# A change to a kernel

A Trainium2 kernel in Tile. Each change is traced through the code before it is run; then its result is given, and at the end why.

## The inputs

From the reference program:

~~~python
D_MODEL = 1024
BATCH = 1
SEQ = 512
DEPTH = 2
DEC_BATCH = 1
DEC_SEQ = 64
PAST_LEN = 512
CHUNK = 64
Q_BLOCK = 128
N_AB_LAYERS = (DEPTH + 1) // 2
N_SB_LAYERS = DEPTH // 2
N_SUB = 3
DN_HEADS = 8
DN_DK = 64
DN_DV = 64
DN_WIDTH = DN_HEADS * DN_DK
DN_CONV = 4
SC_WIDTH = D_MODEL // 2
SC_CONV = 3
AB_PROJ = 3 * DN_WIDTH + DN_HEADS * DN_DV + 2 * DN_HEADS + 3 * SC_WIDTH
AB_OUT = DN_HEADS * DN_DV + SC_WIDTH
SB_HEADS = 16
SB_DH = D_MODEL // SB_HEADS
SB_WIDTH = SB_HEADS * SB_DH
D_FF = 2816
NORM_EPS = 1e-6
kernel_name = 'hybrid_gdn_shortconv_stickbreak_stream_step'
~~~

The reference program's inputs, by name, type and shape:

~~~text
x_prompt: float32 [1, 512, 1024]
x_sample: float32 [1, 64, 1024]
c_prompt: float32 [1, 1024]
c_sample: float32 [1, 1024]
state_delta: float32 [1, 1, 8, 64, 64]
state_qkv_conv: float32 [1, 1, 3, 1536]
state_sconv: float32 [1, 1, 2, 512]
cache_k: float32 [1, 1, 16, 512, 64]
cache_v: float32 [1, 1, 16, 512, 64]
norm_g: float32 [2, 3, 1024]
ada_w: float32 [2, 1024, 9216]
ada_b: float32 [2, 9216]
ff_w_in: float32 [2, 2, 1024, 5632]
ff_w_out: float32 [2, 2, 2816, 1024]
ab_w_in: float32 [1, 1024, 3600]
ab_conv_qkv: float32 [1, 4, 1536]
dn_A_log: float32 [1, 8]
dn_dt_bias: float32 [1, 8]
dn_norm_g: float32 [1, 64]
sc_conv: float32 [1, 3, 512]
ab_w_out: float32 [1, 1024, 1024]
sb_w_qkv: float32 [1, 1024, 3072]
sb_w_out: float32 [1, 1024, 1024]
final_g: float32 [1024]
~~~

## The kernel

This version passes the check below. Parts that the changes do not touch are left out, as marked.

~~~python
from contextlib import ExitStack
import concourse.bass as bass
import concourse.tile as tile
from concourse import mybir
from concourse._compat import with_exitstack
import concourse._compat as _compat
def _warn_once_fixed(msg, *args, **kwargs):
    kwargs.pop("level", None)
    pass
_compat.warn_once_per_call_stack = _warn_once_fixed
_compat.log.warn_once_per_call_stack = _warn_once_fixed
try:
# ... lines 13 to 21 left out
OP = mybir.AluOpType
AX = mybir.AxisListType
P = 128
NT = 576
# ... lines 26 to 28 left out
D = 1024
FF = 2816
CHUNKS = ((0, 8), (8, 8), (16, 6))
EPS = 1e-6
LOV = (2, 5)
AHEAD = 3
LAG = 2
# ... lines 36 to 41 stand in the diff
        n = max(1, len(tiles) // 2)
        out.append([tiles[:n], tiles[n:]] if len(tiles) > 1 else [tiles])
    def ffn(f):
        for j0, nj in CHUNKS:
# ... lines 46 to 48 left out
            for ms in outs(nj):
# ... lines 50 to 70 left out
    for ks in SBO:
        for ms in outs(len(ks)):
# ... lines 73 to 75 left out
MIX0 = [("ab", "k0"), ("q0", "v0"), ("k1", "q1"), ("v1", "z0"), ("C0", "x0"), ("k2", "q2"), ("v2", "z1"), ("B0", "z2"),
        ("C1", "x1"), ("k3", "q3"), ("v3", "z3"), ("C2", "x2"), ("B1", "B2"), ("C3", "x3"), ("B3",)]
# ... lines 78 to 81 left out
def blocks(gr):
    return sum(len(t[2]) for t in gr)
def outs(nk):
    n = 2 if nk > 4 else (4 if nk > 2 else 8)
    return [tuple(range(m, m + n)) for m in range(0, 8, n)]
class Model:
# ... lines 88 to 135 stand in the diff
    def __getattr__(self, op):
        real = getattr(self.eng, op)
        def call(*args, **kw):
# ... lines 139 to 146 stand in the diff
    def cost(self, op, out, ins):
        n = Model.size(out)
        ps = any(str(x.space) == bass.MemoryType.PSUM for x in ins + [out])
# ... lines 150 to 175 stand in the diff
    def tile(self, shape, dt, name, bufs=None):
        kw = {"bufs": bufs} if bufs else {}
# ... lines 178 to 186 stand in the diff
    def clock(self):
        return self.m.t["PE"]
    def spawn(self, gen, at=0.0):
        t = [at, gen, False]
        self.tasks.append(t)
        return t
    def _step(self, t):
        self.running = True
        try:
            t[0] = next(t[1])
        except StopIteration:
            t[2] = True
            self.tasks.remove(t)
        self.running = False
    def tick(self):
        if self.running:
# ... lines 203 to 209 stand in the diff
        self.until(lambda: t[2])
# ... lines 211 to 224 stand in the diff
        for g, gr in enumerate(pr):
            grans.append((i, g))
            offs[i, g] = off
            off += P * blocks(gr) * P
    base = Ring(M, ctx.enter_context(tc.tile_pool(name="base", bufs=1)), 1)
# ... lines 230 to 235 stand in the diff
                                            ("PE", nc.tensor)))
    def dma(out, in_, eng="SP"):
        (nc.sync if eng == "SP" else nc.scalar).dma_start(out, in_)
        outs, ins = ([x] if hasattr(x.tensor, "bufs") else [] for x in (out, in_))
# ... lines 240 to 246 stand in the diff
    cm = base.tile([P, 6, P], F32, name="cm")
    XH = base.tile([P, 8, NT], F32R, name="XH")
    XL = base.tile([P, 8, NT], F32R, name="XL")
    mod = base.tile([P, 2, 9, 8, 2], F32, name="mod")
    ones = base.tile([P, P], F32, name="ones")
    V.memset(ones, 1.0)
    dma(small, a["small"])
    ident, Ule, Lgt, Ulb, Lgb, vis = (cm[:, i, :] for i in range(6))
    sm = {}
    c0 = 0
    for n, sh in SMALL:
# ... lines 258 to 265 left out
        sm[n] = v
# ... lines 267 to 340 left out
        ps = {}
# ... lines 342 to 370 left out
        for c1, c2 in ((0.703952253 * 2.38924456, -0.703952253), (1.5 * (1 + d), -0.5 * (1 + d))):
# ... lines 372 to 388 left out
        ps = psum.tile([P, 288], F32, name="a")
        T.matmul(ps, ones, acc[half], start=True, stop=False)
# ... lines 391 to 422 left out
        for c0, c1, g in GROUPS[half]:
# ... lines 424 to 431 left out
    def ada_tile(pool, cb, l, j, kt):
        w = aw.pop((l, j * 8 + kt))
        for g in range(2):
            jk = pool.tile([P, D], BF, name="jk")
            V.scalar_tensor_tensor(jk, w, 1.0, cb[:, g, :], op0=OP.mult, op1=OP.mult,
                                   accum_out=mod[:, l, j, kt, g:g + 1])
# ... lines 438 to 463 left out
        dma(cb, bass.AP(tensor=a["c"].tensor, offset=a["c"].offset, ap=[[0, P], [D, 2], [1, D]]))
# ... lines 465 to 522 left out
    def mixer0(pool, task, npool):
# ... lines 524 to 527 left out
        LgbR = pool.tile([P, P], F32R, name="LgbR")
# ... lines 529 to 532 left out
        gs = pool.tile([P, 2, 4], F32, name="gs")
        cst = pool.tile([P, 12, 2, 3], F32, name="cst")
        sst = pool.tile([P, 4, 2, 2], F32, name="sst")
        prev = {}
        gdn_tasks = []
        def ab_task(ab):
# ... lines 539 to 578 left out
            A.activation(EG, pg, AF.Exp)
            for i, src in enumerate((beta, EG[:, 0], EG[:, 1])):
                for h in range(2):
                    G.tensor_copy(B9[:, i, :, h:8:2].rearrange("p a n -> p n a"),
                                  src[:, 0:4, h::2])
                    r = slice(h * 64, h * 64 + 64)
                    G.tensor_copy(B9[r, i, :, 8], src[r, 4, h::2])
            for i, src in enumerate((gh, gl)):
                for h in range(2):
                    r = slice(h * 64, h * 64 + 64)
                    G.tensor_copy(gs[r, i], src[r, 4, h::2].bitcast(F32))
            S.spawn(decay_task(0))
        def raw_evac(i, raw, half, ps):
            if half == 0:
                G.memset(raw[:, 0:3], 0.0)
                G.tensor_copy(raw[:, 515:518], sm["sconv_qkv"][:, i])
                A.activation(raw[:, 3:291], ps, AF.Copy)
            else:
                A.activation(raw[:, 291:515], ps[:, 0:224], AF.Copy)
                A.activation(raw[:, 518:582], ps[:, 224:288], AF.Copy)
        def conv(raw, out, w, taps, n):
# ... lines 600 to 606 stand in the diff
                yield S.clock + 300.0
            lock.add(k)
        xs = x.rearrange("p a b -> p (a b)")
        def own(p, name, shape, at):
            if p != 2:
                return pool.tile(shape, F32, name=name, bufs=2)
            n = shape[1] * (shape[2] if len(shape) > 2 else 1)
            v = xs[:, at:at + n]
# ... lines 615 to 621 stand in the diff
                    c = 2 * p + h
                    V.tensor_scalar(rh[:, n], Ule, gh[:, n, c:c + 1].bitcast(F32), None, op0=OP.mult)
                    V.tensor_scalar(rl[:, n], Ule, gl[:, n, c:c + 1].bitcast(F32), None, op0=OP.mult)
                yield M.ready(rh, rl)
                pd = psum.tile([P, 4, P], F32, name="a")
                T.matmul(pd, LgtR, rh, start=True, stop=False)
                T.matmul(pd, LgtR, rl, start=False, stop=True)
                DM[h] = own(p, f"DM{h}", [P, 4, P], 3334 + 512 * h)
                A.activation(DM[h], pd, AF.Exp)
# ... lines 631 to 643 stand in the diff
            nv = own(p, "nv", [P, 4, P], 2822)
            ssq = pool.tile([P, 18], F32, name="ssq")
            sq = t2k(P, 4 * P).rearrange("p (n t) -> p n t", t=P)
            pk = psum.tile([P, 4, P], F32, name="a")
            for n in range(4):
                T.transpose(pk[:, n, :], kq[:, 0, n * P:(n + 1) * P], ident)
            A.activation(ktok, pk, AF.Copy)
            V.tensor_mul(sq, ktok, ktok)
            V.tensor_reduce(ssq[:, 0:8], sq.rearrange("p n (h d) -> p n h d", h=2), axis=AX.X, op=OP.add)
            yield S.clock + 300.0
            pq = psum.tile([P, 4, P], F32, name="a")
            for n in range(4):
                T.transpose(pq[:, n, :], kq[:, 1, n * P:(n + 1) * P], ident)
            sq = t2k(P, 4 * P).rearrange("p (n t) -> p n t", t=P)
            A.activation(sq, pq, AF.Square)
            V.tensor_reduce(ssq[:, 9:17], sq.rearrange("p n (h d) -> p n h d", h=2), axis=AX.X, op=OP.add)
            pt = psum.tile([P, 3, 64], F32, name="a")
            for h, r in enumerate(hs):
# ... lines 662 to 669 stand in the diff
            V.tensor_scalar(ssq, ssq, EPS, None, op0=OP.add)
            rsqrt(ssq, rs, tt)
            nrm = pool.tile([P, 9], F32, name="nrm")
            V.tensor_mul(nrm, ssq[:, 0:9], rs[:, 0:9])
            sc = pool.tile([P, 6, 9], F32, name="sc", bufs=3)
            be, eg, ege = (B9[:, i, p, :] for i in range(3))
            rk, rq = rs[:, 0:9], rs[:, 9:18]
            V.tensor_mul(sc[:, 1], be, rk)
            V.scalar_tensor_tensor(sc[:, 0], sc[:, 1], -1.0, rk, op0=OP.mult, op1=OP.mult)
            V.tensor_mul(sc[:, 2], rk, ege)
            V.tensor_scalar(sc[:, 3], rq, 0.125, None, op0=OP.mult)
            V.tensor_mul(sc[:, 4], sc[:, 3], eg)
            V.tensor_scalar(sc[:, 5], eg, -1.0, None, op0=OP.mult)
            c1, c3, c4, c5, c6, neg = (sc[:, i] for i in range(6))
            yield S.clock + 300.0
            pv = psum.tile([P, 4, P], F32, name="a")
            for n in range(4):
                T.transpose(pv[:, n, :], vt[:, n * P:(n + 1) * P], ident)
            V.tensor_mul(nv.rearrange("p n (h d) -> p (n h) d", h=2), pv.rearrange("p n (h d) -> p (n h) d", h=2),
                         nrm[:, 0:8].unsqueeze(2).to_broadcast([P, 8, 64]))
            V.tensor_scalar(stok[:, 2], stok[:, 2], nrm[:, 8:9], None, op0=OP.mult)
            k3 = ktok.rearrange("p n (h d) -> p (n h) d", h=2)
            G.tensor_mul(k3, k3, c4[:, 0:8].unsqueeze(2).to_broadcast([P, 8, 64]))
            G.tensor_scalar(stok[:, 0], stok[:, 0], c4[:, 8:9], None, op0=OP.mult)
# ... lines 694 to 700 stand in the diff
                    pk = psum.tile([P, 2, 2, P], F32, name="a")
                    for i in range(2):
                        n = n0 + i
                        T.matmul(pk[:, i], kq[hs[h], 0, n * P:(n + 1) * P], kq[hs[h], 0:2, n * P:(n + 1) * P],
                                 start=True, stop=True)
                    for i in range(2):
                        n = n0 + i
                        ci = 2 * n + h
                        V.scalar_tensor_tensor(nat[:, h * 4 + n], pk[:, i, 0], c1[:, ci:ci + 1], DM[h][:, n],
                                               op0=OP.mult, op1=OP.mult)
# ... lines 711 to 819 stand in the diff
            h0, h1 = hs
            yield from take("chunk")
            zst = pool.tile([P, 64], F32, name="zst")
            dma(zst, a["sdelta"][:, p])
            dst = pool.tile([P, 2, 64], F32, name="dst")
            yield M.ready(nat, zst)
            ot = pool.tile([P, 9, 64], F32, name="ot")
            u_s = pool.tile([P, 64], F32, name="us")
            x_s = pool.tile([P, 64], F32, name="xs")
            ps1 = psum.tile([P, 2, 64], F32, name="a")
            for r in hs:
                T.matmul(ps1[r, 0], kq[r, 0, SOFF:CV], zst[r], start=True, stop=True)
                T.matmul(ps1[r, 1], kq[r, 1, SOFF:CV], zst[r], start=True, stop=True)
            V.scalar_tensor_tensor(x_s, ps1[:, 0], neg[:, 8:9], stok[:, 2], op0=OP.mult, op1=OP.add)
            A.activation(ot[:, 8], ps1[:, 1], AF.Copy, scale=c6[:, 8:9])
            Sb = pool.tile([P, P], F32, name="Sb", bufs=2)
            for n in range(4):
                xr = pool.tile([P, 2, 64], F32, name="xr")
                cs = slice(n * P, (n + 1) * P)
                if n:
                    pa = psum.tile([P, 2, 64], F32, name="a")
                    T.matmul(pa, kq[:, 0, cs], Sb, start=True, stop=True)
                    for h in range(2):
                        ci = 2 * n + h
                        V.scalar_tensor_tensor(xr[:, h], pa[:, h], neg[:, ci:ci + 1], nv[:, n, h * 64:h * 64 + 64],
                                               op0=OP.mult, op1=OP.add)
                    pb = psum.tile([P, 2, 64], F32, name="a")
                    T.matmul(pb, kq[:, 1, cs], Sb, start=True, stop=True)
                    for h in range(2):
# ... lines 849 to 854 stand in the diff
                    T.matmul(pu[:, h], nat[:, h * 4 + n], xv[:, h], start=True, stop=True)
                if n == 0:
                    T.matmul(pu[:, 2], nat[:, 8], x_s, start=True, stop=True)
                uu = pool.tile([P, 2, 64], F32, name="uu")
                for h in range(2):
                    ci = 2 * n + h
# ... lines 861 to 867 stand in the diff
                    Sn = pool.tile([P, P], F32, name="Sb", bufs=2)
                    G.memset(Sn[h0, h1], 0.0)
                    G.memset(Sn[h1, h0], 0.0)
                for h, r in enumerate(hs):
                    dst_ap = Sn[r, r] if n < 3 else dst[r, 0]
                    if n:
                        V.scalar_tensor_tensor(dst_ap, Sb[r, r], EG[r, 2, n, 2 * p + h:2 * p + h + 1], pn[r, r],
                                               op0=OP.mult, op1=OP.add)
                    else:
                        V.tensor_copy(dst_ap, pn[r, r])
# ... lines 878 to 883 stand in the diff
                        V.scalar_tensor_tensor(ot[:, ci], po[:, h], c5[:, ci:ci + 1], ot[:, ci], op0=OP.mult, op1=OP.add)
# ... lines 885 to 891 stand in the diff
                        T.matmul(pz[r], stok[r, 0], u_s[r], start=True, stop=True)
                    for h, r in enumerate(hs):
                        V.scalar_tensor_tensor(dst[r, 1], zst[r], EG[r, 2, 4, 2 * p + h:2 * p + h + 1], pz[r],
# ... lines 895 to 897 left out
                yield M.ready(Sb) if n < 3 else S.clock
            dma(o["delta"][:, :, p], dst)
            so = t2k(P, 576).rearrange("p (n t) -> p n t", t=64)
# ... lines 901 to 907 left out
            V.tensor_mul(ot, ot, ro.unsqueeze(2).to_broadcast([P, 9, 64]))
            while p not in zdone:
                yield S.clock + 2000.0
            yield M.ready(ot)
            pt = psum.tile([P, 4, P], F32, name="a")
            for n in range(4):
                T.transpose(pt[:, n, :], ot[:, 2 * n:2 * n + 2], ident)
            V.scalar_tensor_tensor(sy[:, p, 0:NPR], pt.rearrange("p n t -> p (n t)"), sm["dn_g"], sy[:, p, 0:NPR],
                                   op0=OP.mult, op1=OP.mult)
# ... lines 917 to 920 left out
            V.scalar_tensor_tensor(sy[:, p, NPR:NT], pt, sm["dn_g"], sy[:, p, NPR:NT], op0=OP.mult, op1=OP.mult)
        zdone = set()
        raws, conv_in = {}, {}
        def evac_for(names):
            def evac(g, half, ps):
# ... lines 926 to 928 left out
                if nm == "ab":
                    if half == 0:
                        prev["ab"] = pool.tile([P, RAW], F32, name="raw", bufs=4)
                    A.activation(prev["ab"][:64, t0:t1], ps[:64], AF.Copy)
                    if half == 1:
                        prev["abt"] = S.spawn(ab_task(prev["ab"]))
                    return
                i = int(i)
                if c in "kqv":
                    if half == 0:
                        if c == "k":
                            if i == 3:
                                S.until(lambda: len(gdn_tasks) > 0 and gdn_tasks[0][2])
                            if i:
                                S.spawn(decay_task(i))
                            KQ[i] = own(i, "kq", [P, 2, CV], 0)
                        if c == "v":
                            VT[i] = pool.tile([P, RAW], F32, name="raw", bufs=4)[:, :CV]
# ... lines 947 to 949 left out
                    if half == 1:
                        raw = raws.pop(nm)
                        out = {"k": lambda: KQ[i][:, 0], "q": lambda: KQ[i][:, 1], "v": lambda: VT[i]}[c]()
                        G.tensor_copy(cst[:, ti, 0], raw[:, 512:515])
                        G.tensor_copy(cst[:, ti, 1], raw[:, 579:582])
# ... lines 955 to 965 stand in the diff
                        zdone.add(i)
                elif c == "B":
                    if half == 0:
                        bt = pool.tile([P, RAW], F32, name="raw", bufs=4)[:, :NT]
                        conv_in["B", i] = bt
                    A.activation(conv_in["B", i][:, t0:t1], ps, AF.Copy)
                    if half == 1:
                        V.tensor_mul(sy[:, 4 + i], sy[:, 4 + i], conv_in["B", i])
                elif c == "C":
                    if half == 0:
                        conv_in["C"] = pool.tile([P, RAW], F32, name="raw", bufs=4)[:, :NT].rearrange("p (h t) -> p h t", h=2)
                    A.activation(conv_in["C"][:, half], ps, AF.Copy)
                elif c == "x":
                    if half == 0:
                        conv_in["x"] = pool.tile([P, RAW], F32, name="raw", bufs=4)
                        G.memset(conv_in["x"][:, 0:2], 0.0)
                        G.tensor_copy(conv_in["x"][:, 514:516], sm["sconv_sc"][:, i])
# ... lines 983 to 1018 left out
    def mixer1(pool, task, npool):
# ... lines 1020 to 1033 left out
        hs = (slice(0, 64), slice(64, 128))
        def att_pair(p, qf, kf, vf):
# ... lines 1036 to 1113 left out
            def pv(gi):
                po = psum.tile([P, 256], F32, name="a")
# ... lines 1116 to 1182 left out
    with tc.tile_pool(name="ada", bufs=1) as ap, tc.tile_pool(name="ffn", bufs=1) as fp:
# ... lines 1184 to 1208 left out
        cT = ap.tile([P, 8, 2], F32, name="cT")
# ... lines 1210 to 1243 left out
        row = ap.tile([P, D], F32, name="awp", bufs=3)[0:2]
# ... lines 1245 to 1258 left out
        def feed(kt):
# ... lines 1260 to 1265 left out
            if kt == 4:
# ... lines 1267 to 1269 left out
                dma(cm, a["cm"])
        task = feed
        at = S.spawn(ada_task(ap, cb, [(0, j) for j in range(2, 9)], 5600.0))
        task = ffn(0, 0, fp, task, modulated(npool, 0, 1))
        assert at[2]
    with tc.tile_pool(name="m0", bufs=1) as mp:
        mp = Ring(M, mp)
        task = mixer0(mp, task, npool)
    with tc.tile_pool(name="ada", bufs=1) as ap, tc.tile_pool(name="ffn", bufs=1) as fp:
        ap, fp = Ring(M, ap), Ring(M, fp)
        cb = ada_cond(ap)
        at = S.spawn(ada_task(ap, cb, [(1, j) for j in range(9)], 8500.0))
        task = ffn(0, 2, fp, task, modulated(npool, 1, 0))
        task = ffn(1, 0, fp, task, modulated(npool, 1, 1))
        assert at[2]
    with tc.tile_pool(name="m1", bufs=1) as mp:
        mp = Ring(M, mp)
        task = mixer1(mp, task, npool)
    with tc.tile_pool(name="ffn", bufs=1) as fp:
        fp = Ring(M, fp)
        task = ffn(1, 2, fp, task, final)
# ... lines 1291 to 1297 stand in the diff
    from concourse import mybir as _mybir
    from concourse.bass_utils import run_bass_kernel_spmd as _run
    a = {k: _np.asarray(v) for k, v in inputs.items()}
    f32 = _np.float32
    cols = lambda v: v.reshape(-1, P).T
    src = {}
    for f in range(4):
        src["in", f] = a["ff_w_in"][f // 2, f % 2]
        src["out", f] = a["ff_w_out"][f // 2, f % 2]
    src["ab", 0] = a["ab_w_in"][0]
    src["abo", 0] = a["ab_w_out"][0]
    src["sb", 0] = a["sb_w_qkv"][0]
    src["sbo", 0] = a["sb_w_out"][0]
    wab = _np.zeros((D, P), f32)
# ... lines 1312 to 1314 left out
    for pr in plan():
        for gr in pr:
            tiles = []
            for s, f, ks, c in gr:
                w = wab if c == "ab" else src[s, f][:, c:c + P]
                w = w[ks[0] * P:(ks[-1] + 1) * P]
                tiles.append(w.reshape(len(ks), P, P).transpose(1, 0, 2))
            flat.append(_np.concatenate(tiles, axis=1).ravel())
    w = _np.concatenate(flat)
    xall = _np.concatenate([a["x_prompt"][0], a["x_sample"][0]], axis=0)
    xT = xall.T.reshape(8, P, NT).transpose(1, 0, 2)
    ada = a["ada_w"].transpose(0, 2, 1).reshape(2, 72, P, D)
    bc = lambda v: _np.tile(v.reshape(1, -1), (P, 1))
    parts = {
# ... lines 1329 to 1332 left out
        "w_sc": a["sc_conv"][0].T.reshape(4, P, 3).transpose(1, 0, 2).reshape(P, -1),
        "dn_g": _np.concatenate([a["dn_norm_g"][0], a["dn_norm_g"][0]]).reshape(P, 1),
        "dt_bias": bc(a["dn_dt_bias"][0]),
# ... lines 1336 to 1341 stand in the diff
    small = _np.concatenate([parts[n] for n, _ in SMALL], axis=1)
    i = _np.arange(P)
    r, c = i[:, None], i[None, :]
    same = (r // 64) == (c // 64)
    cm = _np.stack([r == c, r <= c, r > c, (r <= c) & same, (r > c) & same,
                    (c < r % 64) & (c < 64)], axis=1).astype(f32)
    ck = a["cache_k"][0, 0].transpose(0, 2, 1).reshape(8, P, 512)
    cv = a["cache_v"][0, 0].reshape(8, 2, 4, P, 64).transpose(0, 3, 2, 1, 4).reshape(8, P, 4, P)
    arrays = {
        "w": w, "x": xT, "ada": ada, "small": small, "cm": cm, "ck": ck, "cv": cv,
        "c": _np.concatenate([a["c_prompt"], a["c_sample"]], axis=0),
# ... lines 1353 to 1355 left out
    arrays = {k: _np.ascontiguousarray(v) for k, v in arrays.items()}
    outs = {"y": (P, 8, NT), "delta": (P, 2, 4, 64), "qkvconv": (P, 12, 2, 3), "sconv": (P, 4, 2, 2),
            "k": (8, P, NT), "v": (8, P, NT)}
    nc = _bacc.Bacc("TRN2", target_bir_lowering=False, num_devices=1)
    ia = {k: nc.dram_tensor(f"in_{k}", v.shape, _mybir.dt.from_np(v.dtype), kind="ExternalInput").ap()
          for k, v in arrays.items()}
# ... lines 1362 to 1369 left out
    sc = got["sconv"].transpose(2, 3, 1, 0).reshape(2, 2, 512)
    kk = got["k"].reshape(16, 64, NT).transpose(0, 2, 1)
    vv = got["v"].reshape(16, 64, NT).transpose(0, 2, 1)
# ... lines 1373 to 1378 left out
~~~

## The check

Each version is built for the chip and then run in the instruction-level simulator with its race detector on. The run must end, and the outputs must be finite and agree with the reference within bounds. A version can fail by a data race, a semaphore race, a deadlock, NaN or inf, wrong values, a read of memory that it has not written, or a refusal by the build. The simulator fills memory that was never written with NaN and refuses most reads of bytes that still belong to an earlier tile. Tile gives a tile its slot at its first write; tiles of one tag take their slots in the order in which the code first writes them, while other ready work may be reordered; a deadlock over slots is found when the kernel is built. The race detector takes semaphore waits and drains, with what follows from them, as order. Queue order serves between TensorE's matmuls and transposes, except in the row-tile case below; on another engine it does not order a compute instruction's write after an earlier compute instruction's read, whatever the distance. It also counts as data races, when nothing orders them, two engines on one PSUM bank and 32-partition quadrant, reads included; two matmuls from different row tiles of one tiling mode into one bank and quadrant; and two Pool instructions in which different Q7 cores both read or both write the same 16 partitions, the cores being counted from each operand's start partition. A wait on an engine's compute instruction covers its earlier compute instructions. Most reads of SBUF or PSUM bytes last written under another tensor's name are refused, padding included.

## Change 1, to the kernel above

~~~diff
--- before.py
+++ after.py
@@ -36,6 +36,7 @@
 RAW = 582
 CV = 579
 SOFF = 515
+SEM = 200.0
 def plan():
     out = []
     def two(tiles):
@@ -88,48 +89,58 @@
     def __init__(self):
         self.t = {"PE": 0.0, "DVE": 0.0, "ACT": 0.0, "POOL": 0.0, "SP": 0.0, "DMA": 0.0}
         self.w, self.r, self.base, self.ring = {}, {}, {}, {}
+        self.table = None
     @staticmethod
     def region(ap):
         v = ap.ap
         if str(ap.space) == bass.MemoryType.DRAM:
-            return 0, 1 << 40
-        lo = ap.offset % v[0][0]
-        return lo, lo + sum(abs(s) * (n - 1) for s, n in v[1:]) + 1
+            return 0, 1 << 40, 0, 1
+        p, lo = divmod(ap.offset, v[0][0])
+        return lo, lo + sum(abs(s) * (n - 1) for s, n in v[1:]) + 1, p, p + v[0][1]
     @staticmethod
     def size(ap):
         n = 1
         for _, c in ap.ap[1:]:
             n *= c
         return n
-    def _end(self, table, ap):
-        lo, hi = self.region(ap)
-        return max((e for a, b, e in table.get(ap.tensor.name, ()) if a < hi and lo < b), default=0.0)
+    def _end(self, table, ap, eng=None):
+        lo, hi, p, q = self.region(ap)
+        return max((e if eng is None else e + (130.0 if eng == f else SEM) for a, b, c, d, f, e in
+                    table.get(ap.tensor.name, ()) if a < hi and lo < b and c < q and p < d), default=0.0)
     def ready(self, *aps):
         return max(self._end(self.w, ap) for ap in aps)
     def alloc(self, key, bufs, name):
         ring = self.ring.setdefault(key, [])
         if len(ring) >= bufs:
             old = ring.pop(0)
-            ends = [e for t in (self.w, self.r) for _, _, e in t.pop(old, ())]
+            ends = [row[-1] for t in (self.w, self.r) for row in t.pop(old, ())]
             self.base[name] = max(ends, default=0.0)
         ring.append(name)
+    def free(self, key, bufs):
+        ring = self.ring.get(key, [])
+        if len(ring) < bufs:
+            return 0.0
+        return max((row[-1] for t in (self.w, self.r) for row in t.get(ring[0], ())), default=0.0)
     def issue(self, eng, outs, ins, cost):
         start = self.t[eng]
         for ap in ins:
-            start = max(start, self._end(self.w, ap) + 60.0)
+            start = max(start, self._end(self.w, ap, eng))
+            if str(ap.space) == bass.MemoryType.PSUM:
+                ends = [row[-1] + SEM for row in self.r.get(ap.tensor.name, ()) if row[4] != eng]
+                start = max([start] + ends)
         for ap in outs:
             start = max(start, self._end(self.w, ap), self._end(self.r, ap), self.base.get(ap.tensor.name, 0.0))
         end = start + cost
         self.t[eng] = end
-        self.mark(outs, ins, end)
+        self.mark(outs, ins, end, eng)
         return end
-    def mark(self, outs, ins, end):
+    def mark(self, outs, ins, end, eng):
         for table, aps in ((self.w, outs), (self.r, ins)):
             for ap in aps:
-                lo, hi = self.region(ap)
+                lo, hi, p, q = self.region(ap)
                 rows = table.setdefault(ap.tensor.name, [])
-                rows[:] = [x for x in rows if not (lo <= x[0] and x[1] <= hi)]
-                rows.append((lo, hi, end))
+                rows[:] = [x for x in rows if not (lo <= x[0] and x[1] <= hi and p <= x[2] and x[3] <= q)]
+                rows.append((lo, hi, p, q, eng, end))
 class Eng:
     def __init__(self, model, name, eng):
         self.m, self.name, self.eng = model, name, eng
@@ -139,8 +150,11 @@
             r = real(*args, **kw)
             aps = [x for x in args if hasattr(x, "tensor")]
             out = kw.get("out", aps[0])
-            ins = [x for x in aps if x is not out] + [x for k, x in kw.items() if k != "out" and k != "accum_out" and hasattr(x, "tensor")]
+            ins = aps[0 if "out" in kw else 1:] + [x for k, x in kw.items() if k not in ("out", "accum_out") and hasattr(x, "tensor")]
             outs = [out] + ([kw["accum_out"]] if "accum_out" in kw else [])
+            if op == "activation" and args[2] not in (AF.Copy, AF.Identity, AF.Square, self.m.table):
+                self.m.table = args[2]
+                self.m.t["ACT"] += 1283.0
             self.m.issue(self.name, outs, ins, self.cost(op, out, ins))
             return r
         return call
@@ -150,26 +164,23 @@
         if self.name == "PE":
             if op == "transpose":
                 return 107.0
-            f32 = ins[0].dtype == F32
-            m = Model.size(ins[0])
-            k = ins[0].ap[0][1]
-            if f32:
-                lo = 213.0 if m > 64 else (107.0 if max(m, k) > 32 else 30.0)
-                return max(lo, n * 1.667)
+            if ins[0].dtype == F32:
+                return max(27.0, n * 1.667)
             return max(107.0, n * 0.417 + 3.0)
         if self.name == "ACT":
-            return n * 0.833 + 200.0
+            return n * 0.833 + (51.0 if ps else 95.0)
         if self.name == "POOL":
             if op == "tensor_tensor" or op in ("tensor_mul", "tensor_add", "tensor_sub"):
                 return n * 2.1 + 90.0
             return n * 1.0 + 90.0
+        f = 130.0 if any(Model.size(x) == 1 for x in ins) and n > 1 else 65.0
         if op == "tensor_reduce":
             n = Model.size(ins[0])
         if op == "reciprocal":
             return n * 6.25 + 65.0
         if op in ("tensor_scalar", "tensor_copy", "memset") and not ps:
-            return n * 0.52 + 65.0
-        return n * 1.04 + 65.0
+            return n * 0.52 + f
+        return n * 1.04 + f
 class Ring:
     def __init__(self, model, pool, bufs=1):
         self.m, self.pool, self.bufs = model, pool, bufs
@@ -178,9 +189,11 @@
         t = self.pool.tile(shape, dt, name=name, **kw)
         self.m.alloc((id(self), name), bufs or self.bufs, t.tensor.name)
         return t
+    def free(self, name, bufs=None):
+        return self.m.free((id(self), name), bufs or self.bufs)
 class Sched:
-    def __init__(self, model):
-        self.m = model
+    def __init__(self, model, room):
+        self.m, self.room = model, room
         self.tasks = []
         self.running = False
     @property
@@ -203,7 +216,7 @@
             return
         while True:
             due = [t for t in self.tasks if t[0] <= self.clock]
-            if not due:
+            if not due or self.room() > self.clock:
                 return
             self._step(due[0])
     def finish(self, t):
@@ -211,14 +224,12 @@
     def until(self, done):
         while not done():
             u = min(self.tasks, key=lambda v: v[0])
-            if u[0] > self.clock:
-                self.m.t["PE"] = u[0]
+            self.m.t["PE"] = max(self.clock, u[0], self.room())
             self._step(u)
 @with_exitstack
 def encoder_step(ctx: ExitStack, tc: tile.TileContext, a, o):
     nc = tc.nc
     M = Model()
-    S = Sched(M)
     pairs = plan()
     grans, offs, off = [], {}, 0
     for i, pr in enumerate(pairs):
@@ -230,6 +241,7 @@
     wst = Ring(M, ctx.enter_context(tc.tile_pool(name="wst", bufs=3)), 3)
     wsp = Ring(M, ctx.enter_context(tc.tile_pool(name="wsp", bufs=2)), 2)
     psum = Ring(M, ctx.enter_context(tc.tile_pool(name="psum", bufs=4, space=bass.MemoryType.PSUM)), 4)
+    S = Sched(M, lambda: psum.free("a"))
     dram = Ring(M, ctx.enter_context(tc.tile_pool(name="dram", bufs=2, space=bass.MemoryType.DRAM)), 2)
     ctx.enter_context(tc.manual_schedule())
     V, A, G, T = (Eng(M, n, e) for n, e in (("DVE", nc.vector), ("ACT", nc.scalar), ("POOL", nc.gpsimd),
@@ -240,7 +252,7 @@
         ap = (outs or ins)[0]
         start = M.issue(eng, outs, ins, 60.0)
         M.t["DMA"] = max(M.t["DMA"], start + 1300.0) + 4.0 * ap.ap[0][1] * Model.size(ap) / 300.0
-        M.mark(outs, ins, M.t["DMA"] + 700.0)
+        M.mark(outs, ins, M.t["DMA"] + 700.0, eng)
     NSM = a["small"].shape[1]
     x = base.tile([P, 8, NT], F32, name="x")
     small = base.tile([P, NSM], F32, name="small")
@@ -600,7 +612,7 @@
             V.tensor_scalar(out, raw[:, 0:n], w[:, 0:1], None, op0=OP.mult)
             for j in range(1, taps):
                 V.scalar_tensor_tensor(out, raw[:, j:j + n], w[:, j:j + 1], out, op0=OP.mult, op1=OP.add)
-        KQ, VT, ST, decay = {}, {}, {}, {}
+        KQ, VT, decay = {}, {}, {}
         lock = set()
         def take(k):
             while k in lock:
@@ -615,7 +627,22 @@
             return v.rearrange("p (a b) -> p a b", b=shape[2]) if len(shape) > 2 else v
         def decay_task(p):
             DM = {}
+            rs2 = pool.tile([P, 2, 64], F32R, name="rs2")
+            for h, r in enumerate((slice(0, 64), slice(64, 128))):
+                for i in range(2):
+                    V.tensor_scalar(rs2[r, i], Ulb[r, r], gs[r, i, p:p + 1], None, op0=OP.mult)
+            yield M.ready(rs2)
+            pd = psum.tile([P, 64], F32, name="a")
+            T.matmul(pd, LgbR, rs2[:, 0], start=True, stop=False)
+            T.matmul(pd, LgbR, rs2[:, 1], start=False, stop=True)
+            PS = pool.tile([P, P], F32, name="PS", bufs=3)
+            G.memset(PS, 0.0)
+            for r in (slice(0, 64), slice(64, 128)):
+                A.activation(PS[r, r], pd[r], AF.Exp)
+                G.affine_select(PS[r, r], PS[r, r], pattern=[[1, 64]], base=0, channel_multiplier=-1,
+                                compare_op=OP.is_ge, fill=0.0)
             for h in range(2):
+                yield max(pool.free("t2k", 3), S.clock)
                 rh = t2k(P, 4 * P, F32R).rearrange("p (n t) -> p n t", t=P)
                 rl = t2k(P, 4 * P, F32R).rearrange("p (n t) -> p n t", t=P)
                 for n in range(4):
@@ -631,13 +658,15 @@
                 G.affine_select(DM[h], DM[h], pattern=[[0, 4], [1, P]], base=0, channel_multiplier=-1,
                                 compare_op=OP.is_ge, fill=0.0)
                 yield S.clock + 500.0
-            decay[p] = DM
+            decay[p] = DM, PS
         def t2k(parts, n, dt=F32):
             return pool.tile([P, NT], dt, name="t2k", bufs=3)[:parts, :n]
         def gdn_pair(p, kq, vt):
             h0, h1 = slice(0, 64), slice(64, 128)
             hs = (h0, h1)
             yield from take("prep")
+            while not prev["abt"][2]:
+                yield S.clock + 300.0
             yield M.ready(kq, vt)
             ktok = own(p, "ktok", [P, 4, P], 2310)
             stok = pool.tile([P, 3, 64], F32, name="stok", bufs=3)
@@ -662,8 +691,8 @@
                 for i, src in enumerate((kq[r, 0, SOFF:CV], kq[r, 1, SOFF:CV], vt[r, SOFF:CV])):
                     T.matmul(pt[r, i, :], src, ident[r, r], start=True, stop=True)
             V.tensor_copy(stok, pt)
-            sq2 = pool.tile([P, 2, 64], F32, name="sqs")
-            G.tensor_mul(sq2, stok[:, 0:2], stok[:, 0:2])
+            sq2 = t2k(P, 128).rearrange("p (n t) -> p n t", t=64)
+            V.tensor_mul(sq2, stok[:, 0:2], stok[:, 0:2])
             V.tensor_reduce(ssq[:, 8:18:9], sq2, axis=AX.X, op=OP.add)
             rs = pool.tile([P, 18], F32, name="rs", bufs=3)
             tt = pool.tile([P, 18], F32, name="tt")
@@ -694,7 +723,7 @@
             nat = own(p, "nat", [P, 9, P], 1158)
             while p not in decay:
                 yield S.clock + 500.0
-            DM = decay[p]
+            DM, PS = decay[p]
             for h in range(2):
                 yield M.ready(DM[h])
                 for n0 in (0, 2):
@@ -711,109 +740,104 @@
                         V.scalar_tensor_tensor(DM[h][:, n], pk[:, i, 1], rk[:, ci:ci + 1], DM[h][:, n],
                                                op0=OP.mult, op1=OP.mult)
                     yield S.clock + 300.0
-            rs2 = pool.tile([P, 2, 64], F32R, name="rs2")
-            for h, r in enumerate(hs):
-                for i in range(2):
-                    G.tensor_scalar(rs2[r, i], Ulb[r, r], gs[r, i, p:p + 1], None, op0=OP.mult)
-            PS = pool.tile([P, P], F32, name="PS", bufs=3)
-            G.memset(PS, 0.0)
             G.memset(nat[:, 8], 0.0)
-            yield M.ready(rs2)
-            pd = psum.tile([P, 64], F32, name="a")
-            T.matmul(pd, LgbR, rs2[:, 0], start=True, stop=False)
-            T.matmul(pd, LgbR, rs2[:, 1], start=False, stop=True)
             pk = psum.tile([P, 2, 64], F32, name="a")
             for h, r in enumerate(hs):
                 T.matmul(pk[r], kq[r, 0, SOFF:CV], kq[r, 0:2, SOFF:CV], start=True, stop=True)
-            ds = pool.tile([P, 64], F32, name="ds")
-            A.activation(ds, pd, AF.Exp)
+            yield M.ready(PS)
             for h, r in enumerate(hs):
-                G.affine_select(ds[r], ds[r], pattern=[[1, 64]], base=0, channel_multiplier=-1,
-                                compare_op=OP.is_ge, fill=0.0)
-            for h, r in enumerate(hs):
-                V.scalar_tensor_tensor(nat[r, 8, r], pk[r, 0], c1[r, 8:9], ds[r], op0=OP.mult, op1=OP.mult)
-                V.scalar_tensor_tensor(PS[r, r], pk[r, 1], rk[r, 8:9], ds[r], op0=OP.mult, op1=OP.mult)
+                V.scalar_tensor_tensor(nat[r, 8, r], pk[r, 0], c1[r, 8:9], PS[r, r], op0=OP.mult, op1=OP.mult)
+                V.scalar_tensor_tensor(PS[r, r], pk[r, 1], rk[r, 8:9], PS[r, r], op0=OP.mult, op1=OP.mult)
             lock.remove("prep")
-            ST[p] = (ktok, stok, nv, sc, nat, DM, PS)
-        def solve(gp):
-            for p in (2 * gp, 2 * gp + 1):
-                while p not in ST:
-                    yield S.clock + 500.0
-            nats = [ST[2 * gp][4], ST[2 * gp + 1][4]]
-            yield M.ready(*nats)
+            yield M.ready(nat)
+            yield from inverse(nat)
+            yield from gdn_chunks(p, ktok, stok, nv, sc, nat, DM, PS)
+        r4 = [slice(32 * i, 32 * i + 32) for i in range(4)]
+        def each(f):
+            for u in range(9):
+                for r in r4:
+                    f(u, r)
+        def spill(src, dst):
+            d = dram.tile([9, P, 32], F32, name="dz")
+            rows, blk = d.rearrange("u p t -> p u t"), d.rearrange("u (b s) t -> (u b) s t", s=32)
+            dma(rows if src.shape[0] == P else blk, src)
+            dma(dst, rows if dst.shape[0] == P else blk)
+        def inverse(nat):
             yield from take("solve")
-            d1 = dram.tile([2, 9, 4, 32, 32], F32, name="d1")
-            for i in range(2):
-                for b in range(4):
-                    r = slice(b * 32, b * 32 + 32)
-                    dma(d1[i, :, b].rearrange("u s t -> s u t"), nats[i][r, :, r])
-            z = pool.tile([P, 9 * P], F32, name="sol", bufs=2)[:72, :1024].rearrange("p (s t) -> p s t", t=32)
-            tb = pool.tile([P, 9 * P], F32, name="sol", bufs=2)[:72, :1024].rearrange("p (s t) -> p s t", t=32)
+            big = lambda n: pool.tile([P, 1024], F32, name="iz", bufs=2)[:n]
+            z, tb = (big(36).rearrange("p (s t) -> p s t", t=32) for _ in range(2))
             G.memset(tb, 0.0)
             G.memset(bass.AP(tensor=tb.tensor, offset=tb.offset, ap=[tb.ap[0], [33, 32]]), 1.0)
-            yield M.ready(d1)
-            dma(z.rearrange("p s t -> p (s t)"), d1.rearrange("i u b s t -> (i u b) (s t)"))
+            cd = t2k(P, 288).rearrange("p (u t) -> p u t", t=32)
+            for b, r in enumerate(r4):
+                (V.tensor_copy(cd[r], nat[r, :, r]) if b % 2 else A.activation(cd[r], nat[r, :, r], AF.Copy))
+            spill(cd, z)
             yield M.ready(z)
-            for j in range(31):
-                tm = pool.tile([72, 256], F32, name="tm")
-                n, m = 31 - j, j + 1
-                v3 = tm[:, :n * m].rearrange("p (a b) -> p a b", b=m)
-                V.tensor_mul(v3, z[:, j, j + 1:].unsqueeze(2).to_broadcast([72, n, m]),
-                             tb[:, j, :m].unsqueeze(1).to_broadcast([72, n, m]))
-                V.tensor_add(tb[:, j + 1:, :m], tb[:, j + 1:, :m], v3)
-                if j in (5, 11, 17, 23):
+            at = lambda t, off, *dims: bass.AP(tensor=t.tensor, offset=t.offset + off, ap=[t.ap[0], [528, 2], *dims])
+            for j in range(15):
+                n, m = 15 - j, j + 1
+                v = bass.AP(tensor=z.tensor, offset=z.offset + 16, ap=[z.ap[0], [496, 2], [32, n], [1, m]])
+                V.tensor_mul(v, at(z, j * 33 + 1, [1, n], [0, m]), at(tb, j * 32, [0, n], [1, m]))
+                tr = at(tb, j * 32 + 32, [32, n], [1, m])
+                V.tensor_add(tr, tr, v)
+                if j == 7:
                     yield M.t["DVE"] - 1500.0
+            yield M.ready(tb)
             A.activation(z, tb.rearrange("p t s -> p s t"), AF.Copy)
+            F, Ft = (pool.tile([P, 9, 32], F32, name=n) for n in ("iF", "iT"))
+            spill(tb, Ft)
             yield M.ready(z)
-            d2 = dram.tile([2, 2, 36, 32, 32], F32, name="d2")
-            dma(d2[0].rearrange("i u x y -> (i u) x y"), tb)
-            dma(d2[1].rearrange("i u x y -> (i u) x y"), z)
-            yield M.ready(d2)
-            Tus = []
+            spill(z, F)
+            yield M.ready(F, Ft)
+            vv = t2k(P, 288).rearrange("p (n t) -> p n t", t=32)
+            G.memset(vv[:, :, 16:32], 0.0)
+            po = psum.tile([P, 9, 16], F32, name="a")
+            each(lambda u, r: T.matmul(po[r, u], nat[r, u, r], Ft[r, u, 0:16], start=True, stop=True))
+            V.tensor_scalar(vv[:, :, 0:16], po, sm["low"], None, op0=OP.mult)
+            yield M.ready(vv)
+            gt, g = (psum.tile([P, 9, 16], F32, name="a") for _ in range(2))
+            each(lambda u, r: T.matmul(gt[r, u], F[r, u], vv[r, u, 0:16], start=True, stop=True))
+            each(lambda u, r: T.matmul(g[r, u], vv[r, u], F[r, u, 16:32], start=True, stop=True))
+            V.tensor_add(Ft[:, :, 0:16], Ft[:, :, 0:16], gt)
+            V.tensor_add(F[:, :, 16:32], F[:, :, 16:32], g)
+            Tu = big(64)[:, :512].rearrange("p (u t) -> p u t", t=64)
+            G.memset(Tu[r4[0], :, 32:64], 0.0)
+            yield M.ready(F, Ft)
+            for i, r in enumerate(r4):
+                (V.tensor_copy(nat[r, :, r], F[r]) if i % 2 else A.activation(nat[r, :, r], F[r], AF.Copy))
             for i in range(2):
-                Tu = pool.tile([P, 9 * P], F32, name="sol", bufs=2).rearrange("p (u t) -> p u t", t=P)
-                Tus.append(Tu)
-                G.memset(Tu, 0.0)
-                for b in range(4):
-                    r = slice(b * 32, b * 32 + 32)
-                    for k, U in enumerate((Tu, nats[i])):
-                        dma(U[r, :, r], d2[k, i].rearrange("(u b) x y -> x u b y", b=4)[:, :, b, :])
+                V.tensor_copy(Tu[r4[i], :, r4[i]], Ft[r4[i], 0:8])
             h0, h1 = slice(0, 64), slice(64, 128)
-            q4 = [slice(32 * i, 32 * i + 32) for i in range(4)]
-            for i in range(2):
-                Tu, nat = Tus[i], nats[i]
-                yield M.ready(Tu, nat)
-                pa = psum.tile([P, 9, 32], F32, name="a")
-                vv = t2k(P, 288).rearrange("p (n t) -> p n t", t=32)
-                for e in (0, 2):
-                    for u in range(9):
-                        T.matmul(pa[q4[e + 1], u], nat[q4[e], u, q4[e + 1]], Tu[q4[e], u, q4[e]], start=True, stop=True)
-                A.activation(vv[q4[1]], pa[q4[1]], AF.Copy)
-                V.tensor_copy(vv[q4[3]], pa[q4[3]])
-                yield M.ready(vv)
-                pa = psum.tile([P, 9, 32], F32, name="a")
-                for e in (0, 2):
-                    for u in range(9):
-                        T.matmul(pa[q4[e], u], vv[q4[e + 1], u], nat[q4[e + 1], u, q4[e + 1]], start=True, stop=True)
-                        T.matmul(pa[q4[e + 1], u], nat[q4[e + 1], u, q4[e + 1]], vv[q4[e + 1], u], start=True, stop=True)
-                for e in (0, 2):
-                    A.activation(nat[q4[e], :, q4[e + 1]], pa[q4[e]], AF.Copy)
-                    V.tensor_copy(Tu[q4[e + 1], :, q4[e]], pa[q4[e + 1]])
-                yield M.ready(Tu, nat)
-                pa = psum.tile([P, 8, 64], F32, name="a")
-                v6 = t2k(P, 512).rearrange("p (n t) -> p n t", t=64)
-                for u in range(8):
-                    T.matmul(pa[h1, u], nat[h0, u, h1], Tu[h0, u, h0], start=True, stop=True)
-                A.activation(v6[h1], pa[h1], AF.Copy)
-                yield M.ready(v6)
-                pa = psum.tile([P, 8, 64], F32, name="a")
-                for u in range(8):
-                    T.matmul(pa[h0, u], v6[h1, u], nat[h1, u, h1], start=True, stop=True)
-                V.tensor_copy(nat[h0, 0:8, h1], pa[h0])
-                gdn_tasks.append(S.spawn(gdn_chunks(2 * gp + i)))
+            pa = psum.tile([P, 9, 32], F32, name="a")
+            vv = t2k(P, 288).rearrange("p (n t) -> p n t", t=32)
+            for e in (0, 2):
+                for u in range(9):
+                    T.matmul(pa[r4[e + 1], u], nat[r4[e], u, r4[e + 1]], Ft[r4[e], u], start=True, stop=True)
+            A.activation(vv[r4[1]], pa[r4[1]], AF.Copy)
+            V.tensor_copy(vv[r4[3]], pa[r4[3]])
+            yield M.ready(vv)
+            pa = psum.tile([P, 9, 32], F32, name="a")
+            for e in (0, 2):
+                for u in range(9):
+                    T.matmul(pa[r4[e], u], vv[r4[e + 1], u], F[r4[e + 1], u], start=True, stop=True)
+            for u in range(9):
+                T.matmul(pa[r4[1], u], F[r4[1], u], vv[r4[1], u], start=True, stop=True)
+            V.tensor_copy(Tu[r4[1], :, r4[0]], pa[r4[1], 0:8])
+            for e in (0, 2):
+                A.activation(nat[r4[e], :, r4[e + 1]], pa[r4[e]], AF.Copy)
+            yield M.ready(Tu, nat)
+            pa = psum.tile([P, 8, 64], F32, name="a")
+            v6 = t2k(P, 512).rearrange("p (n t) -> p n t", t=64)
+            for u in range(8):
+                T.matmul(pa[h1, u], nat[h0, u, h1], Tu[h0, u], start=True, stop=True)
+            A.activation(v6[h1], pa[h1], AF.Copy)
+            yield M.ready(v6)
+            pa = psum.tile([P, 8, 64], F32, name="a")
+            for u in range(8):
+                T.matmul(pa[h0, u], v6[h1, u], nat[h1, u, h1], start=True, stop=True)
+            V.tensor_copy(nat[h0, 0:8, h1], pa[h0])
             lock.remove("solve")
-        def gdn_chunks(p):
-            ktok, stok, nv, sc, nat, DM, PS = ST[p]
+        def gdn_chunks(p, ktok, stok, nv, sc, nat, DM, PS):
             c1, c3, c4, c5, c6, neg = (sc[:, i] for i in range(6))
             kq = KQ[p]
             hs = (slice(0, 64), slice(64, 128))
@@ -849,6 +873,8 @@
                         ci = 2 * n + h
                         A.activation(ot[:, ci], pb[:, h], AF.Copy, scale=c6[:, ci:ci + 1])
                     yield M.ready(xr)
+                else:
+                    yield M.ready(x_s)
                 xv = xr if n else nv[:, 0].rearrange("p (h d) -> p h d", h=2)
                 pu = psum.tile([P, 3, 64], F32, name="a")
                 for h in range(2):
@@ -861,7 +887,7 @@
                     V.tensor_scalar(uu[:, h], pu[:, h], c3[:, ci:ci + 1], None, op0=OP.mult)
                 if n == 0:
                     V.tensor_scalar(u_s, pu[:, 2], c3[:, 8:9], None, op0=OP.mult)
-                yield M.ready(uu)
+                yield M.ready(uu, u_s)
                 pn = psum.tile([P, P], F32, name="a")
                 T.matmul(pn, ktok[:, n], uu, start=True, stop=True)
                 if n < 3:
@@ -878,6 +904,8 @@
                 po = psum.tile([P, 3, 64], F32, name="a")
                 for h in range(2):
                     T.matmul(po[:, h], DM[h][:, n], uu[:, h], start=True, stop=True)
+                if n == 0:
+                    T.matmul(po[:, 2], PS, u_s, start=True, stop=True)
                 for h in range(2):
                     ci = 2 * n + h
                     if n:
@@ -885,7 +913,6 @@
                     else:
                         V.tensor_scalar(ot[:, ci], po[:, h], c5[:, ci:ci + 1], None, op0=OP.mult)
                 if n == 0:
-                    T.matmul(po[:, 2], PS, u_s, start=True, stop=True)
                     V.scalar_tensor_tensor(ot[:, 8], po[:, 2], c5[:, 8:9], ot[:, 8], op0=OP.mult, op1=OP.add)
                     pz = psum.tile([P, 64], F32, name="a")
                     for r in hs:
@@ -955,11 +982,7 @@
                         conv(raw, out, sm["w_qkv"][:, ti], 4, CV)
                         A.activation(out, out, AF.Silu)
                         if c == "v":
-                            if i == 0:
-                                S.finish(prev["abt"])
-                            S.spawn(gdn_pair(i, KQ[i], VT[i]))
-                            if i % 2:
-                                S.spawn(solve(i // 2))
+                            gdn_tasks.append(S.spawn(gdn_pair(i, KQ[i], VT[i])))
                 elif c == "z":
                     A.activation(sy[:, i, t0:t1], ps, AF.Silu)
                     if half == 1:
@@ -1291,7 +1314,7 @@
         S.finish(task[0])
         S.finish(task[1])
 SMALL = [("ada_b", (2, 72)), ("norm_g", (6, 8)), ("final_g", (8,)), ("w_qkv", (12, 4)), ("w_sc", (4, 3)),
-         ("dn_g", (1,)), ("dt_bias", (8,)), ("A_log", (8,)), ("sconv_qkv", (12, 3)), ("sconv_sc", (4, 2)), ("cT", (8, 2)), ("e2", (2,))]
+         ("dn_g", (1,)), ("dt_bias", (8,)), ("A_log", (8,)), ("sconv_qkv", (12, 3)), ("sconv_sc", (4, 2)), ("cT", (8, 2)), ("e2", (2,)), ("low", (1,))]
 def kernel(**inputs):
     import numpy as _np
     import concourse.bacc as _bacc
@@ -1336,6 +1359,7 @@
         "A_log": bc(a["dn_A_log"][0]),
         "sconv_qkv": a["state_qkv_conv"][0, 0].T.reshape(12, P, 3).transpose(1, 0, 2).reshape(P, -1),
         "cT": _np.stack([a["c_prompt"][0], a["c_sample"][0]], axis=1).reshape(8, P, 2).transpose(1, 0, 2).reshape(P, 16),
+        "low": (_np.arange(P)[:, None] % 32 >= 16).astype(f32),
         "e2": _np.eye(P, 2, dtype=f32),
         "sconv_sc": a["state_sconv"][0, 0].T.reshape(4, P, 2).transpose(1, 0, 2).reshape(P, -1),
     }
~~~

### Trace

1. Hunks in order.
- `SEM`, `Model`, `Eng`, `Ring.free`, `Sched`, `dma`: Python timing model only; they move the interleaving of tasks in the trace, which now also looks at `psum.free("a")`.
- `decay_task`: takes over `rs2`, `pd`, `PS` (tag PS, bufs 3); new `A.activation` and `G.affine_select` on `PS[r, r]`; a yield before `rh`, `rl` (tag t2k, bufs 3).
- `gdn_pair`: waits for `abt`; `sq2` moves to t2k and VectorE; `ds` is replaced by `PS`; runs `inverse` and `gdn_chunks` itself.
- `solve` becomes `inverse`: tags dz (DRAM, bufs 2), iz (bufs 2), iF, iT, t2k, PSUM tag a (4 slots); 16-block substitution, new 32×32 matmuls through `each`.
- `gdn_chunks`: arguments, two yields, `T.matmul(po[:, 2], PS, u_s, ...)` moved up.
- `evac`: `gdn_pair` goes into `gdn_tasks`; `SMALL` and `parts` gain `low`.

2. `decay_task`. Is `gs` written before `rs2` reads it? `decay_task(0)` is spawned at the end of `ab_task`, after the `gs` copies. `decay_task(i)` is spawned at `k{i}` without a test of `abt`; the removed `S.finish(prev["abt"])` stood at `v0`, ahead of `k1` in `MIX0`. The passing `decay_task` was covered by that finish; now only simulated timing puts `ab_task` ahead of `decay_task(1)`. The body of `ab_task` (lines 539 to 578) is left out, so this stays a possibility of an unwritten read. `PS` is written whole by `G.memset(PS, 0.0)` before the diagonal blocks. `gs` is float32 `[r, 1]`, a legal pointer scalar starting at the same partition as `Ulb[r, r]`.

3. `sq2` has 128 columns as `[P, 2, 64]`, fully written by `tensor_mul` before the reduce. In the last loop of `gdn_pair`, `nat[r, 8, r]` reads `PS[r, r]` before the next line overwrites it; Tile tracks that write-after-read.

4. `spill(cd, z)`. `cd[r]` gets `nat[r, :, r]` for all four quadrants, so 128 × 9 × 32 elements are written. `d` is `[9, 128, 32]`; `blk` is `[36, 32, 32]`, matching `z` = 36 partitions × 1024. The stride of u, 4096, equals 4 × 1024, so `(u b)` merges.

5. Substitution loop. Offset 528 = 16·32 + 16 is the second diagonal 16-block.
- j = 0: `v` at offset 16, rows 0..14, column 16; second copy at 16 + 496 = 512, rows 16..30, column 0. Both are off-diagonal blocks. The read is `z` offset 1, 15 elements, row 0 columns 1..15.
- j = 7: n = 8, m = 8; read offset 232, row 7 columns 8..15; `v` columns 16..23.
- j = 14: n = 1, m = 15; read 463 and 991; `tr` 480..494 and 1008..1022, below 1024.
The scratch never overlaps the diagonal blocks read. The off-diagonal blocks are taken from `nat` afterwards, and `z` is rewritten by the transposing copy. No fault here.

6. Slots in `inverse`. iz: `z`, `tb`, then `Tu` is third of two slots and needs one of them released; their last readers are the spills, which do not depend on `Tu`. PSUM: `po`, `gt`, `g` are three of four slots with no yield between `gt` and its readers. t2k: `rh`, `rl` live across a yield, and `vv` across another, which fills three slots; a fourth from another task would wait for one of them to be released, and whether that closes a cycle depends on trace order fixed by left-out lines. Possible, not shown.

7. The first `each`. `po` is `[128, 9, 16]` float32 = 576 bytes, one bank. The order is u outer, r inner: u = 0 gives `po[0:32, 0]` from operands at partition 0, then `po[32:64, 0]` from 32, and so on to 96. Row tile i writes quadrant i only. The check counts a race for different row tiles "into one bank and quadrant"; here quadrants differ. The Trainium skill, TensorE: Matmul & The Clock Gate, allows tile positions at 0, 32, 64, 96 with the row from the operands and the column from the output. `gt` (K 32, M 32) follows the same pattern. `g[r, u]` has `lhsT` `vv[r, u]` of 32 columns, whose 16:32 half is set by the memset. All carry `start=True, stop=True`, so nothing accumulates.

8. Later matmuls. First `pa`: row 0 to quadrant 1, row 2 to quadrant 3; disjoint. ScalarE reads quadrant 1 and VectorE quadrant 3. Second `pa`: e = 0 writes quadrant 0 from row tile 1, e = 2 writes quadrant 2 from row tile 3, the last loop writes quadrant 1 from row tile 1. Each quadrant has one row tile. Readers: VectorE on quadrant 1, ScalarE on 0 and 2. `V.tensor_copy(Tu[r4[1], :, r4[0]], pa[r4[1], 0:8])` is 32 × 8 × 32 on both sides.

9. `Tu` coverage for `Tu[h0, u]` (64 partitions × 64): `[0:32, 32:64]` memset, `[0:32, 0:32]` and `[32:64, 32:64]` from `Ft`, `[32:64, 0:32]` from `pa`. All four blocks are written. `nat[h0, u, h1]` for u < 8 was written in prep.

10. Values. With N = `nat` block (row s, column t), `tb` becomes T = (I − Nᵀ)⁻¹ per 16-block: `Ft` = T, `F` = Tᵀ. `po` = Nᵀ·`Ft[:, 0:16]`; rows 16..31 of it equal N[0:16, 16:32]ᵀ·T₁₁, since rows 16..31 of `Ft[:, 0:16]` are zero. `low` zeroes rows 0..15, which include the diagonal of N. `gt` = Fᵀ·vv gives T₂₂·L·T₁₁ in rows 16..31 and zero above. `g` = vvᵀ·`F[:, 16:32]` gives its transpose in rows 0..15 and zero below through the memset half. The copies `nat[r, :, r] = F[r]` come after `po` has read `nat`. The 64 level needs only the upper 64-block of T, which is what `Tu` now holds. The algebra agrees with the old two-level merge.

11. Cross-quadrant VectorE inputs: `tensor_add(Ft, Ft, gt)` has one SBUF and one PSUM input, legal. `G.memset(vv[:, :, 16:32])` and the VectorE write of `0:16` are disjoint columns. `G.memset(Tu[r4[0]...])` starts at partition 0, with no second Pool write of `Tu`.

12. `gdn_chunks`. The moved matmul reads `u_s`, written above it at n = 0, and `PS`, full 128 × 128. It is now a third K = 128 write to `po` ahead of all VectorE reads. `S.until(... gdn_tasks[0][2])` at `k3` still holds pair 0 finished before the third reuse of the tags; `decay_task(3)` takes the fourth `PS` only after it.

13. Space. Removed: sol 2 × 4608, tm 1024, ds 256, sqs 512 = 11008 bytes. Added: iz 8192, iF and iT 2304 = 10496 bytes. The total shrinks. `low` is appended last in `SMALL` and has its part.

14. Weighing. No fault certain on every schedule was found. The possible ones are a slot deadlock on t2k or a under the new interleaving, and `decay_task(1)` tracing ahead of the end of `ab_task`. The riskiest new access is the 32×32 tiling in `each`, closed by `po[r, u]` keeping each row tile in its own quadrant. The forecast is a pass.

Verdict before the run: it passes the check (chance of passing: 57 in 100).

### Result

The version read memory that it had not written, or went out of bounds.

~~~text
RuntimeError: Attempt to read data for sbuf tensor gs_4820 (id: 520) accessed memory that's potentially conflicting with
  - aw_4105 (line 189, id: 447)
~~~

## Trying a fix

Step 2 found this: a `decay_task` spawned at `k{i}` reads `gs` (gs_4820, id 520) before `ab_task` writes it, so its bytes still belong to aw_4105 (line 189, id 447). Every decay task must await `abt`, then its predecessor, keeping ring order.

~~~diff
--- before.py
+++ after.py
@@ -627,4 +627,6 @@
             return v.rearrange("p (a b) -> p a b", b=shape[2]) if len(shape) > 2 else v
         def decay_task(p):
+            while not prev["abt"][2] or (p and p - 1 not in decay):
+                yield S.clock + 300.0
             DM = {}
             rs2 = pool.tile([P, 2, 64], F32R, name="rs2")
~~~

The gate lets no `rs2`, `rh` or `rl` be traced before `ab_task` has ended; `decay_task(0)` is spawned by it and finds it finished one step later. Taking the pairs in order keeps one `rs2` live and pair 0 first in the `PS` and `DM` rings. No space is added. The interleaving moves, so a slot deadlock on t2k or PSUM tag a, hidden so far, remains the main risk. Chance of passing: 63 in 100.

The patched version passed the check.

The patched version passed, so the two waits together close the fault; it was not run on a chip. Waiting for `abt` cures it. `p - 1 not in decay` adds more order than the read of `gs` needs and gives up the interleaving of decay tasks. "Every decay task must await" is too strong: `decay_task(0)` is spawned after the `gs` copies, and no run tested either clause alone. No other place to mend shows in the printed lines.

## Why change 1 failed

The rule comes from the code: a read traced before its producer has no earlier write to wait on. In the passing kernel `S.finish(prev["abt"])` at `v0` completed `ab_task` before `k1` spawned a decay task, and the only printed reader of `gs` stood in `gdn_pair`, spawned after that finish.

A chip would be harmed too: `rs2`, and from it `PS`, would be computed from stale bytes.

The trace in hindsight. Step 2 reached the cause: "now only simulated timing puts `ab_task` ahead of `decay_task(1)`". It then stopped at "this stays a possibility". Step 14 listed it among the possible faults and still forecast a pass, which assumed without checking that the timing was favourable. It also named the 32×32 tiling in `each` as the riskiest new access, while the access that failed was the moved read of `gs`.

The exact timing of `ab_task` lies in left-out lines, but three printed facts pointed to failure:
- The diff adds `while not prev["abt"][2]` to `gdn_pair`, which shows that `ab_task` may be unfinished at `v0`; `k1` is in the next entry of `MIX0`.
- `spawn` defaults to `at=0.0`, and the `gs` read comes before the first yield.
- `tick` now returns early on `self.room() > self.clock`, which can hold `ab_task` back.

With no line that orders the read after the writes, a read of unwritten memory was the likelier forecast, though the printed lines alone do not settle the timing. The offsets of step 5 (232, 463, 991, 1022) and the sums of step 13 (11008, 10496) hold.

To carry over. When a change removes a blocking `S.finish` from a kernel traced by cooperative tasks, list every task spawned after it and find, for each tile it reads, the line that forces the writer to be traced first. A guard added to one consumer and missing from another is a likely read of unwritten memory.
